# A change to a kernel

A Trainium2 kernel in raw Bass. Each change is traced through the code before it is run; then its result is given, and at the end why.

## The inputs

From the reference program:

~~~python
D_MODEL = 1024
BATCH = 1
SEQ = 2048
DEPTH = 2
CHUNK = 64
D_MIX = D_MODEL
HEAD_DIM = 64
ATT_WIDTH = D_MIX // 2
ATT_HEADS = ATT_WIDTH // HEAD_DIM
ATT_KV_HEADS = ATT_HEADS // 4
ATT_GROUP = ATT_HEADS // ATT_KV_HEADS
KV_WIDTH = ATT_KV_HEADS * HEAD_DIM
WINDOW = 128
WINDOW_CHUNKS = WINDOW // CHUNK
POOL_WIDTH = D_MIX // 4
POOL_WINDOWS = (2, 4, 8, 16)
POOL_GROUPS = len(POOL_WINDOWS)
POOL_GROUP_DIM = POOL_WIDTH // POOL_GROUPS
RET_WIDTH = D_MIX // 4
RET_HEADS = RET_WIDTH // HEAD_DIM
ROPE_BASE = 10000.0
IN_SIZES = (ATT_WIDTH, KV_WIDTH, KV_WIDTH, POOL_WIDTH, RET_WIDTH, RET_WIDTH, RET_WIDTH, RET_WIDTH)
D_IN = sum(IN_SIZES)
IN_SPLITS = [int(s) for s in np.cumsum(IN_SIZES)[:-1]]
N_EXPERTS = 32
N_EXPERT_GROUPS = 8
EXPERTS_PER_GROUP = N_EXPERTS // N_EXPERT_GROUPS
TOP_K = 2
D_EXPERT = D_MODEL // 2
EPS = 1e-6
kernel_name = "hybrid_swa_pool_retention_grouped_moe"
_drawn_inputs = setup_inputs
def setup_inputs(seed: int = 0) -> dict:
    key = jax.random.key(seed)
    ks = jax.random.split(key, 16)
    f32 = jnp.float32
    n = lambda k, shape, sc: jax.random.normal(k, shape, f32) * sc
    return {
        "x": n(ks[0], (BATCH, SEQ, D_MODEL), 1.0),
        "norm_mix": 1.0 + n(ks[1], (DEPTH, D_MODEL), 0.1),
        "w_in": n(ks[2], (DEPTH, D_MODEL, D_IN), D_MODEL ** -0.5),
        "q_norm": 1.0 + n(ks[3], (DEPTH, HEAD_DIM), 0.1),
        "k_norm": 1.0 + n(ks[4], (DEPTH, HEAD_DIM), 0.1),
        "sinks": n(ks[5], (DEPTH, ATT_HEADS), 0.5),
        "pool_w": n(ks[6], (DEPTH, POOL_GROUPS, POOL_GROUP_DIM, POOL_GROUP_DIM), POOL_GROUP_DIM ** -0.5),
        "pool_scale": 1.0 + n(ks[7], (DEPTH, POOL_WIDTH), 0.1),
        "w_out": n(ks[8], (DEPTH, D_MIX, D_MODEL), 0.5 * D_MIX ** -0.5),
        "norm_ffn": 1.0 + n(ks[9], (DEPTH, D_MODEL), 0.1),
        "router_w": n(ks[10], (D_MODEL, N_EXPERTS), D_MODEL ** -0.5),
        "router_b": n(ks[11], (N_EXPERTS,), 0.01),
        "w_gate": n(ks[12], (DEPTH, N_EXPERTS, D_MODEL, D_EXPERT), D_MODEL ** -0.5),
        "w_up": n(ks[13], (DEPTH, N_EXPERTS, D_MODEL, D_EXPERT), D_MODEL ** -0.5),
        "w_down": n(ks[14], (DEPTH, N_EXPERTS, D_EXPERT, D_MODEL), 0.5 * D_EXPERT ** -0.5),
    }
def setup_inputs(seed=0):
    import zlib
    import numpy as np
    out = dict(_drawn_inputs(seed))
    spreads = {}
    factors = {'sinks': 6.636}
    for name, (base, spread) in spreads.items():
        noise = np.random.default_rng([zlib.crc32(name.encode()), seed]).standard_normal(out[name].shape)
        drawn = base * np.exp(spread * noise) if base else spread * noise
        out[name] = __import__('jax').numpy.asarray(drawn.astype(out[name].dtype))
    for name, factor in factors.items():
        out[name] = (out[name] * factor).astype(out[name].dtype)
    return out
~~~

## The kernel

This version passes the check below. Parts that the changes do not touch are left out, as marked.

~~~python
from contextlib import ExitStack
import numpy as np
import concourse.bass as bass
from concourse import mybir
P = 128
SEQ, D, DEPTH = 2048, 1024, 2
TILES = SEQ // P
DC = D // P
DIN = 2048
HD = 64
QW, KVW, UW, RW = 512, 128, 256, 256
Q0, K0, V0 = 0, QW, QW + KVW
# ... lines 13 to 15 left out
NE, DE = 32, 512
FC = DE // P
NT = 168
WIDTHS = (P,) + (NT,) * 3 + (155,) * 3 + (150,) * 3 + (145,) + (140,) * 3 + (135,) * 3 + (130,) + (P,) * 14
# ... lines 20 to 26 left out
GMAX = max(GROUPS)
PIECE = D // 4
# ... lines 29 to 34 stand in the diff
ARENA = 26440
WINDOWS = (2, 4, 8, 16)
F32 = mybir.dt.float32
I32 = mybir.dt.int32
U32 = mybir.dt.uint32
ALU = mybir.AluOpType
ACT = mybir.ActivationFunctionType
X = mybir.AxisListType.X
CONSTS = {}
# ... lines 44 to 51 left out
def constant_arrays():
    c = np.zeros((P, NCONST), np.float64)
    def put(name, a):
        at, n = CONSTS[name]
# ... lines 56 to 71 left out
    put("slot0", np.tile(STRIDE * np.arange(NE), (P, 1)))
# ... lines 73 to 84 left out
    at = (np.arange(SEQ) % P + 1)[:, None]
    scale = np.concatenate([gamma[None] ** at, gamma[None] ** -at * HD ** -0.5], 1)
# ... lines 87 to 113 left out
def program(nc, x, small, w_in, w_out, w_gate, w_up, w_down, consts_d, rot_d, pads_d, out):
    hrows = nc.dram_tensor("hrows", (SEQ + PADS, D), F32).ap()
    table = nc.dram_tensor("table", (NE * STRIDE, 2), I32).ap()
    hpieces, opieces = (t.rearrange("t (a c) -> (t a) c", a=4) for t in (hrows, out))
    ohalves = out.rearrange("t (k c) -> (t k) c", k=2)
    with ExitStack() as ctx:
        def sb(name, cols, dt=F32):
            return ctx.enter_context(nc.sbuf_tensor(name, [P, cols], dt))
        def sem(name):
            return ctx.enter_context(nc.semaphore(name))
        bank = [ctx.enter_context(nc.psum_tensor(f"bank{i}", [P, 512], F32)) for i in range(8)]
        bA, bB, bC, bD, bE, bF, bIP0, bIP1 = bank
        bIP = [bIP0, bIP1]
        cst = sb("cst", NCONST)
        def const(name, p0=0, p1=P):
            at, n = CONSTS[name]
            return cst[p0:p1, at:at + n]
        ident, before, ones, causal = (const(n) for n in ("ident", "before", "ones", "causal"))
# ... lines 132 to 142 left out
        gffn8 = par[:, 572:580]
# ... lines 144 to 146 left out
        tab = sb("tab", NE * GMAX * 2, I32)[:, :].rearrange("p (i g c) -> p i g c", i=NE, g=GMAX)
        quarter = sb("quarter", GMAX, I32)
        tab0 = sb("tab0", 2, I32)
        row0 = sb("row0", 1, I32)
        order = sb("order", 32, I32)
        chosen = sb("chosen", 1, I32)
        keyed = sb("keyed", 32)
        stat = sb("stat", 64)
# ... lines 155 to 160 left out
        def part(phase, n):
            at = used[phase]
            used[phase] = at + n
            assert used[phase] <= ARENA, used
            return arena[:, at:at + n]
        xf, xq = part("mix", D), part("mix", D)
        xr = [part("mix", D) for _ in range(2)]
        hq, hT = part("mix", D), part("mix", D).rearrange("p (d n) -> p d n", d=DC)
        proj = [part("mix", DIN) for _ in range(2)]
        h2n, h2T = part("mix", D), part("mix", D).rearrange("p (d n) -> p d n", d=DC)
        sq, qn, kn = part("mix", 640), part("mix", 512), part("mix", 256)
        rivals = sq[:, 0:256].rearrange("p (g j k) -> p g j k", g=8, j=4)
        keys, hot_keys, ranks, count = sq[:, 0:32], sq[:, 32:96], sq[:, 96:98], sq[:, 98:102]
        rk = part("mix", 512)
        rtmp = part("mix", 1024).rearrange("p (n h d) -> p n h d", n=4, h=8)
        rt = [part("mix", 512).rearrange("p (n h d) -> p n h d", n=2, h=8) for _ in range(2)]
# ... lines 177 to 193 left out
        mixT = part("mix", D).rearrange("p (d n) -> p d n", d=DC)
        es, sc, bi, losses = (part("mix", 32) for _ in range(4))
        r32, oh1, oh2, pick, slots, junk = (part("mix", 32) for _ in range(6))
# ... lines 197 to 202 stand in the diff
        xT_all = [part("moe", DC * 32 * GMAX) for _ in range(2)]
        sgm_all, hTm_all = (part("moe", FC * NT) for _ in range(2))
        rows0 = xg[0][:, 0:D]
        piece = part("moe", NE * GMAX).bitcast(I32).rearrange("p (i g) -> p i g", i=NE)
        consts_full, pad_rows = sem("consts_full"), sem("pad_rows")
        par_full, wout_full = sem("par_full"), sem("wout_full")
        win_scaled = sem("win_scaled")
        win_full = [sem(f"win_full{n}") for n in range(4)]
        win0_full = [sem(f"win0_full{q}") for q in range(4)]
        xr_full, rt_full = ([sem(f"{n}_full{b}") for b in range(2)] for n in ("xr", "rt"))
        xf_full, xq_full = sem("xf_full"), sem("xq_full")
        x_stored, h_stored, table_clear = sem("x_stored"), sem("h_stored"), sem("table_clear")
        w_full = [[sem(f"w_full{g}{b}") for b in range(2)] for g in range(3)]
# ... lines 216 to 221 stand in the diff
        proj_psum, proj_ready = sem("proj_psum"), sem("proj_ready")
        qk_ready, rope_ready, pe_qkrT = sem("qk_ready"), sem("rope_ready"), sem("pe_qkrT")
        qkT_ready, rT_ready, pe_scores = sem("qkT_ready"), sem("rT_ready"), sem("pe_scores")
        neg_max, exp_done, probs_ready = sem("neg_max"), sem("exp_done"), sem("probs_ready")
        inner_ready, pe_h2T, h2T_ready, pe_router = sem("inner_ready"), sem("pe_h2T"), sem("h2T_ready"), sem("pe_router")
        pe_ykv, kvd_read, ysq_ready, z_ready = sem("pe_ykv"), sem("kvd_read"), sem("ysq_ready"), sem("z_ready")
        exp_gate, silu_ready, yc_ready = sem("exp_gate"), sem("silu_ready"), sem("yc_ready")
        pe_pT, pT_ready, maps_ready, pe_fold, fold_ready = sem("pe_pT"), sem("pT_ready"), sem("maps_ready"), sem("pe_fold"), sem("fold_ready")
# ... lines 230 to 233 left out
        hq_full, pe_parts, h2T_half, r2_ready, sumsq_2, h2n_ready = sem("hq_full"), sem("pe_parts"), sem("h2T_half"), sem("r2_ready"), sem("sumsq_2"), sem("h2n_ready")
# ... lines 235 to 241 left out
        x_turned, xT_ready = sem("x_turned"), sem("xT_ready")
        y_turned, y_scaled = sem("y_turned"), sem("y_scaled")
# ... lines 244 to 252 left out
        def xT_at(b, w):
            return xT_all[b].rearrange("p (n w) -> p n w", n=DC)[:, :, 0:w]
# ... lines 255 to 263 left out
        def wait_alone(e, s, value):
            e.wait_ge(s, value)
            e.sem_inc(passed, 1)
# ... lines 267 to 271 left out
        def experts(run):
            for i in range(NE):
                run(i, i // 2, i % 2, WIDTHS[i])
# ... lines 275 to 278 left out
        def read_rounds(e, l):
            wait_alone(e, rounds_ready, l + 1)
            return e.value_load(rounds[0:1, 0:1], min_val=1, max_val=ROUNDS)
        def rows(t):
            return bass.ds(t * P, P)
        @block.sync
        def _(e):
# ... lines 286 to 288 left out
            with e.Fori(0, DEPTH) as l:
# ... lines 290 to 320 left out
                with e.If(l > 0):
                    load_par()
                    wait_alone(e, x_adds, h0 * 2 + 1)
                    load_pieces(0)
                    load_x(xf, xf_full, 0)
                def rest():
                    load_win(3, 0, DC, win_full[3])
                    e.dma_start(wout[:, :, :], w_out[bass.ds(l, 1)].rearrange(
# ... lines 329 to 337 stand in the diff
                    t0 = l * TILES + s
                    wait_alone(e, x_new, t0 * 2)
                    e.dma_start(out[rows(s - 1), :], xr[1 - b]).then_inc(x_stored, 16)
                    if s < TILES - 1:
                        wait_alone(e, h2T_ready if s > 1 else hT_ready, t0 - 1 if s > 1 else t0 + 1)
                        wait_alone(e, x_stored, t0 * 16)
                        for a in range(4):
                            e.dma_start(hq[32 * a:32 * a + 32, :].rearrange("p (g c) -> p g c", g=4),
                                        out[rows(s - 1), PIECE * a:PIECE * a + PIECE].rearrange("(g s) c -> s g c", g=4)).then_inc(hq_full, 16)
# ... lines 347 to 359 stand in the diff
                        e.dma_start(rt[b].rearrange("p n h d -> p (n h d)"), rot_d[rows(s), :]).then_inc(rt_full[b], 16)
                        if has_next(s):
                            wait_alone(e, sumsq_f, t0 + 1)
# ... lines 363 to 365 left out
                        if tail:
                            wait_alone(e, x_stored, (t0 - 1) * 16)
# ... lines 368 to 372 left out
                def load_weights(i, b, n=None):
                    for g in range(2):
                        for k, w in enumerate((w_gate, w_up)):
                            src = w[bass.ds(l, 1), bass.ds(i, 1), :, :].rearrange("o u (p d) f -> p (o u d) f", d=DC)
                            e.dma_start(wexp[:, b, g, k * 2048:(k + 1) * 2048].rearrange("p (d f) -> p d f", d=4),
                                        src[:, 4 * g:4 * g + 4, :]).then_inc(w_full[g][b], 16)
                    if n is not None:
                        wait_alone(e, down_done, n + 1)
                    for k in range(2):
                        src = w_down[bass.ds(l, 1), bass.ds(i, 1), k * 256:(k + 1) * 256, :]
                        e.dma_start(wexp[:, b, 2, k * 2048:(k + 1) * 2048].rearrange("p (f c) -> p f c", f=2),
                                    src.rearrange("o u (f p) c -> p (o u f) c", p=P)).then_inc(w_full[2][b], 16)
# ... lines 385 to 396 left out
                R = read_rounds(e, l)
                with e.Fori(0, R) as r:
                    h = e.snap(halves)
                    wait_alone(e, x_adds, h * 2 + 1)
                    def expert(i, half, b, w):
                        n = h * 2 + i
                        wait_alone(e, gu_done, n * 2 + 2)
                        if i == 0:
                            first = e.value_load(order[0:1, 0:1], min_val=0, max_val=NE - 1)
                            slot = e.snap(first * STRIDE + r * w)
                            with e.If(r > 0):
                                load_table0(slot)
                        if i < NE - 1:
                            following = e.value_load(order[0:1, i + 1:i + 2], min_val=0, max_val=NE - 1)
                            load_table(i + 1, e.snap(following * STRIDE + r * WIDTHS[i + 1]), tab_full[(i + 1) % 4])
                        if i == 0:
# ... lines 413 to 419 stand in the diff
                    e.reg_add(halves, halves, NE // 2)
            wait_alone(e, x_adds, e.snap(halves) * 2 + 1)
# ... lines 422 to 428 stand in the diff
            for k in range(2):
                e.memset(v0w[k], 0.0)
# ... lines 431 to 437 left out
            e.tensor_copy(tab[:, :, :, 0], const("spare").unsqueeze(1).to_broadcast([P, NE, GMAX]))
            e.drain()
            halves = e.alloc_register("pool_halves")
# ... lines 441 to 446 stand in the diff
                    o = 1 - b
                    if back:
# ... lines 449 to 452 left out
                    if front:
# ... lines 454 to 456 left out
                        dst = rk.rearrange("p (h k d) -> p h k d", h=8, k=2)
# ... lines 458 to 490 left out
                        for ph, total in ((slice(0, 64), sums), (slice(64, P), sums2)):
# ... lines 492 to 495 left out
                            e.tensor_tensor(dT[b][ph], total[ph, :, 16:],
                                            const("per_window", ph.start, ph.stop).unsqueeze(2).to_broadcast([64, 2, P]), ALU.mult)
                        e.drain()
                        e.tensor_tensor(dT[b], dT[b], uT[:, :, 16:], ALU.subtract).then_inc(pool_ready, 1)
# ... lines 500 to 505 stand in the diff
                            e.indirect_dma_start(
                                table, bass.IndirectOffsetOnAxis(ap=sloti[b][:, k:k + 1].bitcast(U32), axis=0),
                                pay[b][:, 2 * k:2 * k + 2], None).then_inc(slots_written, 16)
                        wait_alone(e, slots_written, (t0 - 1) * 32)
                        e.nop().then_inc(slots_free, 1)
                steps(e, step)
# ... lines 512 to 519 stand in the diff
                        e.tensor_tensor(piece[:, i, 0:GROUPS[i]], tab[:, i, 0:GROUPS[i], 0], quarter[:, 0:GROUPS[i]], ALU.add)
                        if i == NE - 1:
                            for k in range(2):
                                e.tensor_scalar(piece[:, i, GMAX - 2 + k:GMAX - 1 + k], tab[:, i, GMAX - 1, 0:1], 0.5, float(k), ALU.mult, ALU.add)
# ... lines 524 to 538 stand in the diff
                        if i >= 2:
                            wait_alone(e, x_turned, h * 2 + i - 1)
                        for g in range(GATHERS[i]):
                            e.indirect_dma_start(xg[b][:, g * PIECE:(g + 1) * PIECE], None, hpieces, bass.IndirectOffsetOnAxis(
                                ap=piece[:, i, g:g + 1].bitcast(U32), axis=0)).then_inc(gathered[b], 16)
                    def add(i, b, w):
                        done = turn * TURN_PARTS + sum(PARTS[:i])
                        if i == NE - 1:
                            for k in range(2):
                                wait_alone(e, y_scaled, done + k + 1)
                                e.indirect_dma_start(ohalves, bass.IndirectOffsetOnAxis(
# ... lines 550 to 555 stand in the diff
                                                 ysb[b][:, 0:D], None, compute_op=ALU.add).then_inc(added, 16)
                        else:
# ... lines 558 to 562 left out
                        wait_alone(e, added, (turn * TURN_ADDS + sum(ADDS[:i + 1])) * 16)
                        e.nop().then_inc(x_adds, 1)
                    def expert(i, half, b, w):
                        gather(i, b, w)
                        if i >= 2:
                            add(i - 2, b, WIDTHS[i - 2])
# ... lines 569 to 574 left out
        def _(e):
            halves = e.alloc_register("act_halves")
            e.reg_mov(halves, 0)
            turns = e.alloc_register("act_turns")
# ... lines 579 to 581 left out
            with e.Fori(0, DEPTH) as l:
# ... lines 583 to 603 left out
                def step(s, b, front, back, tail):
# ... lines 605 to 626 left out
                    if back:
                        e.wait_ge(neg_max, t0)
                        for k in range(2):
                            for g in range(4):
                                n = 4 * k + g
                                a(pr[:, k, g], (bC, bD)[k][:, g * P:(g + 1) * P], ACT.Exp, bias=stat[:, 16 + n:17 + n],
                                  scale=1.0, accum_out=stat[:, 24 + n:25 + n])
# ... lines 634 to 642 left out
                    def router():
# ... lines 644 to 647 left out
                        a(es, bA[:, 256:288], ACT.Exp, scale=stat[:, 1:2]).then_inc(exp_router, 1)
                    def sumsq_new(s, o):
                        e.wait_ge(x_new, (l * TILES + s) * 2)
                        a(squares, xr[o], ACT.Square, accum_out=stat[:, 4:5]).then_inc(sumsq_2, 1)
                    def h2T_in():
                        e.wait_ge(pe_h2T, l * 2 + s - TILES + 1)
                        a(h2T[:, 4:8], bB[:, :].rearrange("p (d n) -> p d n", d=4), ACT.Copy).then_inc(h2T_half, 1)
                    if tail and not back:
# ... lines 656 to 661 stand in the diff
                            a(ysq[:, k], (bE, bF)[k][:, 256:384].rearrange("p (h e) -> p h e", h=2), ACT.Square)
                        e.drain().then_inc(ysq_ready, 1)
                    if front:
# ... lines 665 to 667 left out
                        a(rfb, bA[:, 384:512], ACT.Copy).then_inc(rfb_ready, 1)
# ... lines 669 to 678 left out
                    if front:
                        e.wait_ge(proj_psum, t0 * 4 + 4)
                        a(proj[b][:, 1536:2048], bIP1[:, :], ACT.Copy, scale=rf[b]).then_inc(proj_ready, 1)
                    if back:
                        e.wait_ge(pe_pv, t0)
# ... lines 684 to 703 stand in the diff
                                if k == 0:
                                    e.wait_ge(down_half, turn * TURN_ROWS + sum(BY_ROWS[:i + 1]))
                                else:
                                    e.wait_ge(down_done, h * 2 + i + 3)
                                a(ysb[b][:, 512 * k:512 * k + 512], (bF, bIP0)[k][:, :], ACT.Copy,
                                  scale=weight.bitcast(F32)).then_inc(y_scaled, 1)
                            e.drain().then_inc(y_turned, 1)
# ... lines 711 to 715 left out
                    def expert(i, half, b, w):
                        n = h * 2 + i
                        sgm = at_width(sgm_all, w)
                        if i > 0:
                            y_scale(i - 1, 1 - b)
                        e.wait_ge(gu_done, n * 2 + 5)
                        a(sgm[:, 0:2], bC[:, 0:3 * w].rearrange("p (k n) -> p k n", n=w)[:, 0::2], ACT.Silu).then_inc(silu_done, 1)
                        a(sgm[:, 2], gu_at(2, 0, w), ACT.Silu).then_inc(silu_done, 1)
                        e.wait_ge(gu_done, n * 2 + 6)
                        a(sgm[:, 3], gu_at(3, 0, w), ACT.Silu).then_inc(silu_done, 1)
# ... lines 726 to 730 left out
        def _(e):
# ... lines 732 to 757 left out
            def bc(ap, shape):
                return ap.to_broadcast(shape)
# ... lines 760 to 764 left out
            with e.Fori(0, DEPTH) as l:
# ... lines 766 to 769 left out
                v.tensor_copy(base[:, :], const("slot0"))
# ... lines 771 to 776 left out
                e.wait_ge(x_adds, e.snap(halves) * 2 + 1)
                hT_of(0)
                norm_front(l, 0, 0)
                def norm_2(s, o):
                    t0 = l * TILES + s
# ... lines 782 to 789 stand in the diff
                def add_x(s, o, k):
                    e.wait_ge(pe_oproj, (l * TILES + s - 1) * 2 + k + 1)
# ... lines 792 to 794 left out
                    v.tensor_tensor(xr[o][:, cols], xr[o][:, cols], bIP[k][:, :], ALU.add).then_inc(x_new, 1)
                def step(s, b, front, back, tail):
# ... lines 797 to 831 left out
                        e.drain().then_inc(neg_max, 1)
                    if tail and s != TILES:
# ... lines 834 to 839 stand in the diff
                        e.wait_ge(exp_gate, t0)
                        v.tensor_scalar(eg, eg, 1.0, None, ALU.add)
# ... lines 842 to 844 left out
                        v.tensor_tensor(sg, eg, proj[o][:, RG0:RG0 + RW], ALU.mult).then_inc(silu_ready, 1)
# ... lines 846 to 967 left out
                def place(l, s, b, bank=bE):
# ... lines 969 to 972 left out
                    v.tensor_copy(pay[b][:, :].rearrange("p (k c) -> p k c", k=2)[:, :, 0], tok[:, :])
                    e.drain()
# ... lines 975 to 980 stand in the diff
                    v.tensor_tensor_reduce(junk, oh2, slots, 1.0, 0.0, ALU.mult, ALU.add, slotf[:, 1:2])
# ... lines 982 to 987 stand in the diff
                    v.scalar_tensor_tensor(out=r32, in0=junk, scalar=32.0, in1=const("place32"), op0=ALU.mult, op1=ALU.add)
# ... lines 989 to 991 left out
                    v.scalar_tensor_tensor(out=junk, in0=r32, scalar=ranks[:, 0:1], in1=const("place32"),
# ... lines 993 to 999 stand in the diff
                    v.tensor_copy(chosen[:, :], ranks[:, 1:2]).then_inc(chosen_ready, 1)
                v.tensor_scalar(tok[:, :], bc(const("token"), [P, 2]), 4.0, None, ALU.mult)
                e.drain()
                steps(e, step)
                v.tensor_tensor(base[:, :], base[:, :], const("slot0"), ALU.subtract)
# ... lines 1005 to 1013 left out
                for k, what in enumerate((ranks[:, 0:1], const("token"))):
# ... lines 1015 to 1020 stand in the diff
                e.drain()
                v.tensor_tensor(junk, junk, const("per_width"), ALU.mult)
# ... lines 1023 to 1028 left out
                e.drain()
                v.tensor_reduce(count[:, 1:2], junk[:, 0:ROUNDS], X, ALU.add)
# ... lines 1031 to 1037 stand in the diff
                        xT = xT_at(b, w)
                        e.wait_ge(gathered[b], (turn * LANE_GATHERS[b] + lane_gathers_to(i)) * 16)
# ... lines 1040 to 1047 left out
                        v.tensor_tensor(xT, xT, bc(gffn8.unsqueeze(2), [P, DC, w]), ALU.mult).then_inc(xT_ready, 1)
                    def y_turn(i, n, b, w):
# ... lines 1050 to 1053 left out
                        for k, bk in enumerate((bF, bIP0, bIP1)):
                            m = 3 if k < 2 else 2
# ... lines 1056 to 1066 stand in the diff
                        if i >= 1 and not BY_ROWS[i - 1]:
                            y_turn(i - 1, n - 1, 1 - b, WIDTHS[i - 1])
                        e.wait_ge(silu_done, n * 3 + 1)
                        v.tensor_tensor(hTm[:, 0], sgm[:, 0], gu_at(0, 1, w), ALU.mult).then_inc(hid_ready, 1)
                        e.wait_ge(silu_done, n * 3 + 2)
                        v.tensor_tensor(hTm[:, 1:3], sgm[:, 1:3], bD[:, 0:3 * w].rearrange("p (k n) -> p k n", n=w)[:, 0::2],
                                        ALU.mult).then_inc(hid_ready, 1)
                        e.wait_ge(silu_done, n * 3 + 3)
                        v.tensor_tensor(hTm[:, 3], sgm[:, 3], gu_at(3, 1, w), ALU.mult).then_inc(hid_ready, 1)
                        if i < NE - 1:
                            x_in(i + 1, n + 1, 1 - b, WIDTHS[i + 1])
# ... lines 1078 to 1081 left out
        def _(e):
            halves = e.alloc_register("pe_halves")
            e.reg_mov(halves, 0)
            turns = e.alloc_register("pe_turns")
            e.reg_mov(turns, 0)
            mm = nc.tensor.matmul
# ... lines 1088 to 1090 left out
            with e.Fori(0, DEPTH) as l:
                e.wait_ge(y_turned, e.snap(halves) * 2 + 1)
                e.wait_ge(par_full, (l + 1) * 16)
                def step(s, b, front, back, tail):
# ... lines 1095 to 1196 left out
                    if back:
                        e.wait_ge(qkT_ready, t0)
                        for g in range(2):
                            for c in range(2):
                                for a in range(2):
                                    ph = slice(64 * a, 64 * a + 64)
                                    q = qT[ph, g, c].rearrange("p j n -> p (j n)")
                                    at = (2 * g + c) * P
                                    dst = (bC, bD)[a]
# ... lines 1206 to 1225 left out
                        project(t0 - 1, b, 1, (4, DC))
                    if tail and not back:
# ... lines 1228 to 1233 stand in the diff
                    if tail and s != TILES:
                        router_parts()
# ... lines 1236 to 1272 left out
                    if back:
# ... lines 1274 to 1276 left out
                        for g in range(2):
                            for c in range(2):
                                for a in range(2):
                                    ph = slice(64 * a, 64 * a + 64)
                                    val = (v0w[o] if c == 0 else proj[o][:, V0:V0 + KVW])[:, 64 * g:64 * g + 64]
                                    dst = bF[ph, :].rearrange("p (j n) -> p j n", j=4)[:, 2 * g:2 * g + 2, 64 * c:64 * c + 64]
# ... lines 1283 to 1295 left out
                    elif s == TILES:
# ... lines 1297 to 1299 left out
                        router_fold()
                        project(t0, o, 1, (2, DC))
# ... lines 1302 to 1326 stand in the diff
                        start = d == 0 and k == 0 and f != 1
                        return mm(gu_at(f, k, w), lhs, xT[:, d, 0:w], start=start, stop=(d == DC - 1), skip_group_check=True)
                    def expert(i, half, b, w):
                        n = h * 2 + i
                        hTm = at_width(hTm_all, w)
                        e.wait_ge(xT_ready, n + 1)
                        if i == 0:
                            wait_alone(e, xT_part, turn + 1)
                        wait_alone(e, w_full[0][b], (h + half + 1) * 32)
                        for d in range(4):
                            for k in range(2):
                                for f in range(FC):
                                    hidden(b, f, k, d, w)
                        wait_alone(e, w_full[1][b], (h + half + 1) * 32)
                        for f in range(FC):
                            for k in range(2):
                                for d in range(4, DC):
                                    j = hidden(b, f, k, d, w)
                            if f >= 2:
                                j.then_inc(gu_done, 1)
                        e.wait_ge(y_turned, n + 1)
                        wait_alone(e, w_full[2][b], (h + half + 1) * 32)
                        if BY_ROWS[i]:
                            for f, k in ((0, 0), (1, 0), (0, 1), (1, 1), (2, 0), (3, 0), (2, 1), (3, 1)):
                                if k == 0 and f != 2:
                                    wait_alone(e, hid_ready, n * 3 + (1, 2, 2, 3)[f])
                                columns = wexp[:, b, 2, f * D:f * D + D].rearrange("p (d a j) -> p a d j", d=DC, a=4)
                                j = mm((bF, bIP0)[k][:, :], hTm[:, f, 0:w], columns[:, 2 * k:2 * k + 2], start=(f == 0), stop=(f == FC - 1))
                                if f == FC - 1:
                                    j.then_inc(down_done if k else down_half, 1)
                            return
                        for f in range(FC):
                            if f != 2:
                                wait_alone(e, hid_ready, n * 3 + (1, 2, 2, 3)[f])
                            for d in range(DC):
                                lhs = wexp[:, b, 2, f * D + d * P:f * D + d * P + P]
# ... lines 1363 to 1369 stand in the diff
def kernel(**inputs):
    import concourse.bacc as bacc
# ... lines 1372 to 1376 left out
    arrays.update((name, by_quarters(inputs[name], 2)) for name in ("w_gate", "w_up"))
# ... lines 1378 to 1386 left out
~~~

## The check

Each version is built for the chip and then run in the instruction-level simulator with its race detector on. The run must end, and the outputs must be finite and agree with the reference within bounds. A version can fail by a data race, a semaphore race, a deadlock, NaN or inf, wrong values, a read of memory that it has not written, or a refusal by the build. The simulator fills memory that was never written with NaN and refuses most reads of bytes that still belong to an earlier tile.

## Change 1, to the kernel above

~~~diff
--- before.py
+++ after.py
@@ -29,6 +29,7 @@
 ROUNDS = -(-SEQ // NT)
 STRIDE = ROUNDS * NT
 PADS = 512
+PAD_STORES = 2 * (PADS // P) + 2
 EPS = 1e-6
 BIG = 1e30
 FIRST = 4096
@@ -197,6 +198,9 @@
         g2, g2n = part("mix", 16).rearrange("p (g k) -> p g k", g=8), part("mix", 16).rearrange("p (g k) -> p g k", g=8)
         g8 = [part("mix", 8) for _ in range(6)]
         slotf = part("mix", 2)
+        first_hot, first_pick, first_at = part("mix", 32), part("mix", 32), part("mix", 2)
+        spots = [rt[0].rearrange("p n h d -> p (n h d)")[:, P * k:P * k + P] for k in range(2)]
+        by_column = [proj[0][:, D * k:D * k + D] for k in range(2)]
         sloti = [sb(f"sloti{b}", 2, I32) for b in range(2)]
         pay = [sb(f"pay{b}", 4, I32) for b in range(2)]
         xg, ysb = ([part("moe", GMAX * PIECE) for _ in range(2)] for _ in range(2))
@@ -216,6 +220,7 @@
         tab_full = [sem(f"tab_full{j}") for j in range(4)]
         slots_written, added = sem("slots_written"), sem("added")
         gathered = [sem(f"gathered{b}") for b in range(2)]
+        early_in, spots_ready, pe_numbers, columns_ready = sem("early_in"), sem("spots_ready"), sem("pe_numbers"), sem("columns_ready")
         tab0_in, rows0_in, chosen_ready, down_half = sem("tab0_in"), sem("rows0_in"), sem("chosen_ready"), sem("down_half")
         pe_rows0, xT_part = sem("pe_rows0"), sem("xT_part")
         sumsq_f, rf_ready, hT_ready = sem("sumsq_f"), sem("rf_ready"), sem("hT_ready")
@@ -329,9 +334,10 @@
                         "o (d p) c -> p (o d) c", p=P)).then_inc(wout_full, 16)
                     with e.If(l == 0):
                         wait_alone(e, x_adds, 1)
-                        for k in range(PADS // P):
+                        for k in range(-2, PADS // P):
                             e.dma_start(hrows[SEQ + k * P:SEQ + (k + 1) * P, :], h2n).then_inc(pad_rows, 16)
-                            e.dma_start(out[SEQ + k * P:SEQ + (k + 1) * P, :], h2n).then_inc(pad_rows, 16)
+                            if k >= 0:
+                                e.dma_start(out[SEQ + k * P:SEQ + (k + 1) * P, :], h2n).then_inc(pad_rows, 16)
                     e.dma_start(table.rearrange("(p n) k -> p (n k)", p=P),
                                 pads_d.rearrange("(p n) k -> p (n k)", p=P)).then_inc(table_clear, 16)
                 def store_x(s, b):
@@ -347,13 +353,18 @@
                 def step(s, b, front, back, tail):
                     t0 = l * TILES + s
                     if s == TILES:
+                        wait_alone(e, slots_written, (t0 - 2) * 32)
+                        wait_alone(e, chosen_ready, l + 1)
+                        chosen0 = e.value_load(chosen[0:1, 0:1], min_val=0, max_val=NE - 1)
+                        e.dma_start(tab[:, 0, 0, :], table[bass.ds(e.snap(chosen0 * STRIDE), P), :]).then_inc(early_in, 16)
                         wait_alone(e, proj_psum, (l + 1) * TILES * 4)
-                        wait_alone(e, chosen_ready, l + 1)
-                        load_weights(e.value_load(chosen[0:1, 0:1], min_val=0, max_val=NE - 1), 0)
+                        load_weights(chosen0, 0)
                         store_x(TILES - 1, 1 - b)
                     if tail:
                         wait_alone(e, h2n_ready, t0 - 1)
-                        e.dma_start(hrows[rows(s - 2), :], h2n).then_inc(h_stored, 16)
+                        if s == TILES:
+                            wait_alone(e, rows0_in, h0 // (NE // 2) * 16 + 16)
+                        e.dma_start(hrows[rows(s - 2), :], h2n if s <= TILES else hq).then_inc(h_stored, 16)
                     if front:
                         if tail:
                             wait_alone(e, rope_ready, t0 - 1)
@@ -413,7 +424,6 @@
                             with e.If(r > 0):
                                 wait_alone(e, down_done, n + 1)
                                 load_weights(first, b)
-                            wait_alone(e, x_turned, h * 2 + 1)
                         else:
                             load_weights(e.value_load(order[0:1, i:i + 1], min_val=0, max_val=NE - 1), b, n)
                     experts(expert)
@@ -422,7 +432,7 @@
             e.wait_ge(x_stored, DEPTH * TILES * 16)
             e.wait_ge(h_stored, DEPTH * TILES * 16)
             e.wait_ge(table_clear, DEPTH * 16)
-            e.wait_ge(pad_rows, PADS // P * 32)
+            e.wait_ge(pad_rows, PAD_STORES * 16)
         @block.gpsimd
         def _(e):
             e.memset(h2n, 0.0)
@@ -441,6 +451,11 @@
             e.reg_mov(halves, 0)
             turns = e.alloc_register("pool_turns")
             e.reg_mov(turns, 0)
+            def fetch_rows(slots0):
+                e.tensor_scalar(row0[:, :], slots0, 0.25, None, ALU.mult)
+                e.drain()
+                e.indirect_dma_start(rows0, None, hrows, bass.IndirectOffsetOnAxis(
+                    ap=row0[:, 0:1].bitcast(U32), axis=0)).then_inc(rows0_in, 16)
             with e.Fori(0, DEPTH) as l:
                 def step(s, b, front, back, tail):
                     t0 = l * TILES + s
@@ -500,6 +515,11 @@
                         e.drain()
                     if isinstance(s, int) and s == 1:
                         wait_alone(e, table_clear, (l + 1) * 16)
+                    if s == TILES:
+                        wait_alone(e, early_in, (l + 1) * 16)
+                        wait_alone(e, h_stored, (t0 - 2) * 16)
+                        wait_alone(e, sumsq_f, (l + 1) * TILES)
+                        fetch_rows(tab[:, 0, 0, 0:1])
                     if tail:
                         wait_alone(e, slots_ready, t0 - 1)
                         for k in range(2):
@@ -512,8 +532,8 @@
                 R = read_rounds(e, l)
                 wait_alone(e, h_stored, (l + 1) * TILES * 16)
                 wait_alone(e, x_stored, (l + 1) * TILES * 16)
-                e.wait_ge(pad_rows, PADS // P * 32)
-                with e.Fori(0, R):
+                e.wait_ge(pad_rows, PAD_STORES * 16)
+                with e.Fori(0, R) as r:
                     h = e.snap(halves)
                     turn = e.snap(turns)
                     def pieces(i):
@@ -524,15 +544,11 @@
                         elif BY_ROWS[i]:
                             e.tensor_scalar(piece[:, i, GMAX - 1:GMAX], tab[:, i, GMAX - 1, 0:1], 0.25, None, ALU.mult)
                         e.drain()
-                    def gather_rows(turn):
-                        wait_alone(e, tab0_in, turn * 16 + 16)
-                        e.tensor_scalar(row0[:, :], tab0[:, 0:1], 0.25, None, ALU.mult)
-                        e.drain()
-                        e.indirect_dma_start(rows0, None, hrows, bass.IndirectOffsetOnAxis(
-                            ap=row0[:, 0:1].bitcast(U32), axis=0)).then_inc(rows0_in, 16)
                     def gather(i, b, w):
                         if i == 0:
-                            gather_rows(turn)
+                            with e.If(r > 0):
+                                wait_alone(e, tab0_in, turn * 16 + 16)
+                                fetch_rows(tab0[:, 0:1])
                             return
                         wait_alone(e, tab_full[i % 4], (turn * tables_to(NE - 4 + i % 4) + tables_to(i)) * 16)
                         pieces(i)
@@ -550,6 +566,11 @@
                                     ap=piece[:, i, GMAX - 2 + k:GMAX - 1 + k].bitcast(U32), axis=0), ysb[b][:, 512 * k:512 * k + 512], None,
                                     compute_op=ALU.add).then_inc(added, 16)
                         elif BY_ROWS[i]:
+                            if i == 0:
+                                wait_alone(e, tab0_in, turn * 16 + 16)
+                                wait_alone(e, rows0_in, turn * 16 + 16)
+                                e.tensor_scalar(row0[:, :], tab0[:, 0:1], 0.25, None, ALU.mult)
+                                e.drain()
                             wait_alone(e, y_scaled, done + 2)
                             row = row0[:, 0:1] if i == 0 else piece[:, i, GMAX - 1:GMAX]
                             e.indirect_dma_start(out, bass.IndirectOffsetOnAxis(ap=row.bitcast(U32), axis=0),
@@ -656,6 +677,11 @@
                         h2T_in()
                     if tail and s != TILES:
                         router()
+                    if tail and not back:
+                        own = xr[1 - TILES % 2]
+                        a(by_column[1].rearrange("p (d a i) -> p a d i", a=4, d=DC), own.rearrange("p (a d i) -> p a d i", a=4, d=DC),
+                          ACT.Copy, scale=stat[:, 5:6]).then_inc(columns_ready, 1)
+                        a(hq, own, ACT.Copy, scale=stat[:, 5:6]).then_inc(h2n_ready, 1)
                     if back:
                         e.wait_ge(pe_ykv, t0)
                         for k in range(2):
@@ -684,20 +710,31 @@
                         a(mixT[:, 0:4].rearrange("p j n -> p (j n)"), bF[:, :], ACT.Copy).then_inc(attn_ready, 1)
                         if s == TILES:
                             router()
+                            e.wait_ge(h2n_ready, t0 - 1)
+                            a(by_column[0].rearrange("p (d a i) -> p a d i", a=4, d=DC), h2n.rearrange("p (a d i) -> p a d i", a=4, d=DC),
+                              ACT.Copy).then_inc(columns_ready, 1)
                         if s != TILES - 1:
                             sumsq_new(s, o)
                 steps(e, step)
+                def rows0_in_columns(turn):
+                    e.wait_ge(pe_rows0, turn + 1)
+                    for d in range(4, DC):
+                        a(xT_at(0, P)[:, d], bD[:, (d - 4) * P:(d - 3) * P], ACT.Copy, scale=gffn8[:, d:d + 1])
+                    e.drain().then_inc(xT_part, 1)
+                rows0_in_columns(e.snap(turns))
                 R = read_rounds(e, l)
-                with e.Fori(0, R):
+                wait_alone(e, h_stored, (l + 1) * TILES * 16)
+                wait_alone(e, x_stored, (l + 1) * TILES * 16)
+                with e.Fori(0, R) as r:
                     h = e.snap(halves)
                     turn = e.snap(turns)
-                    e.wait_ge(pe_rows0, turn + 1)
-                    for d in range(4, DC):
-                        a(xT_at(0, P)[:, d], bB[:, (d - 4) * P:(d - 3) * P], ACT.Copy, scale=gffn8[:, d:d + 1])
-                    e.drain().then_inc(xT_part, 1)
+                    with e.If(r > 0):
+                        rows0_in_columns(turn)
                     def y_scale(i, b):
                         if BY_ROWS[i]:
                             weight = tab0[:, 1:2] if i == 0 else tab[:, i, GMAX - 1, 1:2]
+                            if i == 0:
+                                wait_alone(e, tab0_in, turn * 16 + 16)
                             if i >= 2:
                                 e.wait_ge(x_adds, h * 2 + i)
                             for k in range(2):
@@ -782,8 +819,10 @@
                     e.wait_ge(sumsq_2, t0)
                     rstd(stat[:, 5:6], stat[:, 4:5], D)
                     v.tensor_scalar(stat[:, 1:2], stat[:, 5:6], -1.0, None, ALU.mult).then_inc(r2_ready, 1)
+                    if s == TILES:
+                        return
                     if isinstance(s, int) and s == 1:
-                        e.wait_ge(pad_rows, PADS // P * 32)
+                        e.wait_ge(pad_rows, PAD_STORES * 16)
                     else:
                         e.wait_ge(h_stored, (t0 - 1) * 16)
                     v.tensor_scalar(h2n, xr[o], stat[:, 5:6], None, ALU.mult).then_inc(h2n_ready, 1)
@@ -834,6 +873,8 @@
                         h2T_in()
                         if not back:
                             norm_2(TILES, 1 - TILES % 2)
+                            e.wait_ge(pe_numbers, l + 1)
+                            spot(0)
                     if s == TILES:
                         add_x(TILES - 1, b, 1)
                     if back:
@@ -975,6 +1016,8 @@
                     e.wait_ge(pe_rank, t0 - 1)
                     v.tensor_tensor(slots, bank[:, 384:416], base[:, :], ALU.add)
                     e.drain()
+                    if s == TILES + 1:
+                        spot(1)
                     v.tensor_tensor(base[:, :], bank[:, 416:448], base[:, :], ALU.add)
                     v.tensor_tensor_reduce(junk, oh1, slots, 1.0, 0.0, ALU.mult, ALU.add, slotf[:, 0:1])
                     e.drain()
@@ -982,6 +1025,14 @@
                     e.drain().then_inc(rank_read, 1)
                     v.tensor_copy(sloti[b][:, :], slotf).then_inc(slots_ready, 1)
                     v.tensor_scalar(tok[:, :], tok[:, :], float(4 * P), None, ALU.add)
+                def spot(k):
+                    v.tensor_tensor(first_pick, first_hot, pick, ALU.mult)
+                    e.drain()
+                    v.scalar_tensor_tensor(out=r32, in0=slots, scalar=1.0, in1=first_pick, op0=ALU.add, op1=ALU.mult)
+                    e.drain()
+                    v.tensor_reduce(first_at[:, 1:2], r32, X, ALU.add)
+                    e.drain()
+                    v.tensor_scalar(spots[k], bF[:, 0:P], first_at[:, 0:1], first_at[:, 1:2], ALU.add, ALU.is_equal).then_inc(spots_ready, 1)
                 def choose():
                     v.tensor_tensor(junk, const("slot0"), base[:, :], ALU.subtract)
                     e.drain()
@@ -993,7 +1044,9 @@
                                            op0=ALU.is_equal, op1=ALU.mult)
                     v.scalar_tensor_tensor(out=keyed[:, :], in0=r32, scalar=ranks[:, 0:1], in1=const("first"),
                                            op0=ALU.is_equal, op1=ALU.mult)
-                    e.drain()
+                    v.tensor_scalar(first_hot, r32, ranks[:, 0:1], None, ALU.is_equal)
+                    e.drain()
+                    v.tensor_tensor_reduce(r32, first_hot, const("slot0"), 1.0, 0.0, ALU.mult, ALU.add, first_at[:, 0:1])
                     v.tensor_reduce(ranks[:, 1:2], junk, X, ALU.add)
                     v.tensor_tensor(keyed[:, :], keyed[:, :], const("keys"), ALU.add)
                     e.drain()
@@ -1015,6 +1068,13 @@
                     v.scalar_tensor_tensor(out=hot_keys[:, 32 * k:32 * k + 32], in0=const("place32"), scalar=ranks[:, 1:2],
                                            in1=bc(what, [P, 32]), op0=ALU.is_equal, op1=ALU.mult)
                 e.drain().then_inc(keys_ready, 1)
+                def rows0_in_columns(turn):
+                    xT0 = xT_at(0, P)
+                    e.wait_ge(pe_rows0, turn + 1)
+                    v.tensor_tensor(xT0[:, 0:4], bC[:, :].rearrange("p (d n) -> p d n", d=4),
+                                    bc(gffn8[:, 0:4].unsqueeze(2), [P, 4, P]), ALU.mult).then_inc(xT_ready, 1)
+                    e.drain().then_inc(x_turned, 1)
+                rows0_in_columns(e.snap(turns))
                 e.wait_ge(pe_order, l + 1)
                 v.tensor_copy(order[:, :], bB[:, 32:64])
                 v.tensor_scalar(junk, bB[:, 0:32], 1.0 / 32, None, ALU.mult)
@@ -1031,7 +1091,8 @@
                 e.drain()
                 v.tensor_copy(rounds[:, :], count[:, 1:2]).then_inc(rounds_ready, 1)
                 R = read_rounds(e, l)
-                with e.Fori(0, R):
+                wait_alone(e, h_stored, (l + 1) * TILES * 16)
+                with e.Fori(0, R) as r:
                     h = e.snap(halves)
                     turn = e.snap(turns)
                     def x_in(i, n, b, w):
@@ -1056,11 +1117,8 @@
                             y = ysb[b][:, 0:g * PIECE].rearrange("p (g d r) -> p d g r", g=g, d=DC)
                             v.transpose(y[:, 3 * k:3 * k + m], windows(bk, 0, m, w, w))
                         e.drain().then_inc(y_turned, 1)
-                    xT0 = xT_at(0, P)
-                    e.wait_ge(pe_rows0, turn + 1)
-                    v.tensor_tensor(xT0[:, 0:4], bA[:, :].rearrange("p (d n) -> p d n", d=4),
-                                    bc(gffn8[:, 0:4].unsqueeze(2), [P, 4, P]), ALU.mult).then_inc(xT_ready, 1)
-                    e.drain().then_inc(x_turned, 1)
+                    with e.If(r > 0):
+                        rows0_in_columns(turn)
                     def expert(i, half, b, w):
                         n = h * 2 + i
                         sgm, hTm = at_width(sgm_all, w), at_width(hTm_all, w)
@@ -1228,6 +1286,7 @@
                         e.wait_ge(x_new, (t0 - 1) * 2)
                         e.wait_ge(kvd_read, t0 - 1)
                         h2T_turn(b)
+                        mm(bF[:, 0:P], ones, causal, start=True, stop=True).then_inc(pe_numbers, 1)
                     chunk(1)
                     if first:
                         fold(1)
@@ -1302,25 +1361,32 @@
                         rank(t0)
                     elif tail:
                         if not back:
+                            rows_turn(e.snap(turns))
+                            add_spots(0)
                             e.wait_ge(rank_read, t0 - 1)
                             rank(t0)
+                            add_spots(1).then_inc(pe_rows0, 1)
+                def rows_turn(turn):
+                    wait_alone(e, rows0_in, turn * 16 + 16)
+                    for d in range(DC):
+                        dst = (bC, bD)[d // 4][:, d % 4 * P:d % 4 * P + P]
+                        for a in range(4):
+                            at = a * PIECE + d * 32
+                            j = mm(dst[32 * a:32 * a + 32], rows0[:, at:at + 32], ident, start=(d % 4 == 0), stop=True,
+                                   skip_group_check=True)
+                    return j
+                def add_spots(k):
+                    e.wait_ge(columns_ready, l * 2 + k + 1)
+                    e.wait_ge(spots_ready, l * 2 + k + 1)
+                    for d in range(DC):
+                        j = mm((bC, bD)[d // 4][:, d % 4 * P:d % 4 * P + P], by_column[k][:, d * P:d * P + P], spots[k], start=False, stop=True, skip_group_check=True)
+                    return j
                 steps(e, step)
                 e.wait_ge(keys_ready, l + 1)
                 mm(bB[:, 0:64], ones, hot_keys[:, :], start=True, stop=True).then_inc(pe_order, 1)
-                R = read_rounds(e, l)
                 e.wait_ge(x_new, (l + 1) * TILES * 2)
                 wait_alone(e, rank_read, (l + 1) * TILES + 1)
-                with e.Fori(0, R):
-                    h = e.snap(halves)
-                    turn = e.snap(turns)
-                    e.wait_ge(y_turned, h * 2 + 1)
-                    wait_alone(e, rows0_in, turn * 16 + 16)
-                    for d in range(DC):
-                        dst = (bA, bB)[d // 4][:, d % 4 * P:d % 4 * P + P]
-                        for a in range(4):
-                            at = a * PIECE + d * 32
-                            j = mm(dst[32 * a:32 * a + 32], rows0[:, at:at + 32], ident, start=True, stop=True)
-                    j.then_inc(pe_rows0, 1)
+                def turn_of(h, turn):
                     def hidden(b, f, k, d, w):
                         xT = xT_at(b, w)
                         lhs = wexp[:, b, d // 4, k * 2048 + d % 4 * 512 + f * P:k * 2048 + d % 4 * 512 + f * P + P]
@@ -1363,7 +1429,18 @@
                                 dst = (bF, bIP0, bIP1)[d // 3][:, (d % 3) * w:(d % 3) * w + w]
                                 j = mm(dst, lhs, hTm[:, f, 0:w], start=(f == 0 and d % 3 == 0), stop=(f == FC - 1), skip_group_check=True)
                         j.then_inc(down_done, 1)
-                    experts(expert)
+                    return expert
+                turn_of(e.snap(halves), e.snap(turns))(0, 0, 0, WIDTHS[0])
+                R = read_rounds(e, l)
+                with e.Fori(0, R) as r:
+                    h, turn = e.snap(halves), e.snap(turns)
+                    expert = turn_of(h, turn)
+                    with e.If(r > 0):
+                        e.wait_ge(y_turned, h * 2 + 1)
+                        rows_turn(turn).then_inc(pe_rows0, 1)
+                        expert(0, 0, 0, WIDTHS[0])
+                    for i in range(1, NE):
+                        expert(i, i // 2, i % 2, WIDTHS[i])
                     e.reg_add(halves, halves, NE // 2)
                     e.reg_add(turns, turns, 1)
 _SMALL = ["norm_mix", "norm_ffn", "q_norm", "k_norm", "sinks", "pool_w", "pool_scale", "router_w", "router_b"]
~~~

### Trace

1. Hunks in order.
 - `PAD_STORES` = 2*4+2 = 10.
 - New mix parts `first_hot`, `first_pick`, `first_at` (66 columns). Views `spots` on `rt[0]` and `by_column` on `proj[0]`.
 - Four new semaphores.
 - Sync: two more zero stores to `hrows`; an early table read into `tab[:, 0, 0, :]`; a `rows0_in` wait before tile 14's row store; tile 15 stored from `hq`; one `x_turned` wait removed.
 - Pool: `fetch_rows` at s == 16, then only for r > 0; `row0` rebuilt in `add(0)`.
 - ACT: fills `by_column` and `hq`; column copies now read bD.
 - DVE: `norm_2(TILES)` returns early; `spot`, `first_hot`; column copies read bC.
 - PE: numbers into bF; `rows_turn` and `add_spots` into bC/bD; expert 0 before the rounds are read.

2. Pad count. `range(-2, 4)` makes 6 stores to `hrows` and 4 to `out`, so 10*16 = 160 = `PAD_STORES * 16`. The extra two give rows 1792..2047 zeros. Later stores there come from an `h2n` written after DVE's `pad_rows` wait, so they are ordered.

3. Arena overlap. From the mix parts: xf 0, xq 1024, xr 2048 and 3072, hq 4096, hT 5120, proj[0] 6144, proj[1] 8192, h2n 10240, h2T 11264. With GMAX 6 (168 rows in groups of 32; the GROUPS line is left out): xg 0 and 1536, ysb 3072 and 4608, xT 6144 and 7680, sgm 9216, hTm 9888..10560, piece 10560..10752. So `rows0` lies on xf, xT[0] on both `by_column` views, and hTm reaches into h2n. The total of the mix parts cannot be formed, as several are left out.

4. Does the early gather into `rows0` destroy an xf still needed? Pool waits `sumsq_f, (l + 1) * TILES`, the same kind of release sync uses before refilling xf (`sumsq_f, t0 + 1`). For l = 0 that is 16, tile 15's squares. xf is free.

5. Table read against pool's scatters. At s = 16, l = 0, t0 = 16. Sync waits `slots_written` 14*32, tiles 0..13. Pool waits `early_in` before scattering tile 14, so the read has finished first. For l = 1, `early_in` 32 and t0 = 32 work the same way.

6. `hrows` gather against row stores. Pool waits `h_stored` 14*16, tiles 0..13. Sync holds tile 14's store on `rows0_in`, h0 // 16 * 16 + 16 = 16; after R rounds h0 = 16R, so 16R+16, matching R earlier gathers. Is that a cycle? Fetch needs `early_in`, issued by sync at the head of the same step, and tile 13's store from step 15. `chosen_ready` was already awaited by sync in that step; the place where `choose` is called is left out. Nothing printed sends DVE's choice back to tile 14's store. No cycle shows.

7. `h2n_ready` now has two incrementers. DVE reaches l*16+15; ACT awaits that value (`t0 - 1` at s = 16) before its own increment at s = 17, making l*16+16. Sync then stores `hq`. DVE's next increments come in the next layer, behind `x_adds`, and the MoE loop waits for the row stores. The increments are ordered.

8. Who writes `stat[:, 5:6]` before ACT scales by it? `norm_2(TILES)` does the rstd before its return and raises `r2_ready` on the following write of stat 1. ACT calls `router()` first, whose exponential uses `stat[:, 1:2]`; its wait line is left out, but that read needs the same release. Does another reader still hold `hq`? Its last load is for s = 14 (`s < TILES - 1`), and router results for tile 15 precede the write.

9. `by_column` on `proj[0]`. At s = 16 the back stage uses `proj[1]` (o = 1) and `v0w[1]` for the older chunk. ACT writes `by_column[0]` after `pe_pv` for tile 15, so PE's step 15 matmuls are complete, as matmuls finish in order. `proj[0]` has no printed reader left.

10. `spot` arithmetic. `first_at[:, 0]` = slot0 of the chosen expert; `first_at[:, 1]` = (slot+1) if the token goes there, else 0. bF holds column sums of `causal`; if that is ones for k <= n, column n is n+1 (its definition is left out), so equality picks n = rank. A rank of 128 or more matches nothing; a zero never equals n+1+slot0. At s = 17 `spot(0)` runs before tile 15's router, so `slots` and `pick` are still tile 14's; `spot(1)` sits in `place` after the drain of the new slots.

11. bF. The numbers matmul follows `x_new (t0-1)*2` = all 32 for l = 0, hence tile 15's output projection, hence ACT's `mixT` read of bF. DVE waits `pe_numbers`. The down projection touches bF only after `hid_ready`, long past `spot(1)`.

12. PSUM accumulation. `rows_turn` uses start only at d % 4 == 0, for each a. On the Trainium skill's PSUM page a starting matmul clears the bits of its bank and 32-partition quadrant; so columns d = 1..3 find clear bits and overwrite, and `add_spots` with start=False then adds on set bits. Trip d = 0: four quadrants cleared, columns 0..127 set; d = 3: columns 384..511; d = 4 begins bD. Layout: h2n column a*256+d*32+i goes to d*128+a*32+i, output partition 32a+i, as `rows0[:, at:at + 32]` gives. Unwritten slots hold pad rows, zeros.

13. Waits of `add_spots`: `columns_ready` and `spots_ready` at l*2+k+1. ACT raises them at s = 16 then 17; DVE raises spot(0), which needs `pe_numbers`, issued earlier on PE, then spot(1) after `rank(t0)`. PE issues `add_spots(0)`, `rank`, `add_spots(1)` in that order. No cycle. `pe_rows0` rides on the final matmul, so xT[0] overwrites `by_column` only afterwards.

14. PE runs expert 0 before the rounds are read. The removed `read_rounds` had ordered PE behind DVE's read of `bB[:, 0:64]`. Does expert 0 write bB? Printed gate reads use bC and bD, three widths each, eight tiles in all, so two more lie in a third bank; its mapping is left out. The retained `rank_read` wait fits bE, the default rank bank. For bC and bD, `xT_ready` and `xT_part` follow both copies out. No printed line puts expert 0 in bB.

15. MoE writes against mix stores. ACT waits `h_stored` and `x_stored` before sgm and ysb; DVE waits `h_stored` before hTm; pool waits both before xg[1] and piece. DVE's ysb writes for expert 1 sit behind pool's gather, so behind `x_stored`.

16. The removed `x_turned` wait in sync. Weights for expert 1 follow `read_rounds`; DVE raises `rounds_ready` after `rows0_in_columns` and after `pe_order`, so all PE mix reads are complete. Later rounds have `x_adds` and `gu_done`.

17. `tab0` and `row0`. ACT's weight read gained `tab0_in, turn * 16 + 16`; `add(0)` waits `tab0_in` and `rows0_in` before rewriting `row0`, then drains. For r = 0 the scatter thus uses the full list, tiles 14 and 15 included. For r = 1 `fetch_rows` comes after the former turn's `added` waits.

18. Middle and last rounds. For r > 0 PE waits `y_turned h*2+1` before bC/bD are rewritten, covering all 32 former experts; pe_rows0, xT_ready, x_turned and xT_part each rise once per turn in either branch.

19. Weighing. No fault is met on the printed lines. The riskiest new access is `rows_turn` and its early gather into xf and bC/bD, closed by `sumsq_f, (l + 1) * TILES`, `rows0_in` and `x_new`. What remains is the hidden third gate bank and the hidden `causal`. The forecast is a pass.

Verdict before the run: it passes the check (chance of passing: 75 in 100).

### Result

The version passed the check.

## Why change 1 passed

A near version failed with a data race:

~~~text
RaceCondition: Single-core race (core 0)
READ(tab0) without proper synchronization with prior op WRITE(tab0) that updates tab0_in to 16, but this READ only waited on tab0_in >= 0. The prior op is SDMA packets on HWDGE queue of SP (qSPDynamicHW) engines 0,1,2,3,4,5,6,7,8,9,10,11,12,13,14,15 (#228 on engine 0).
Prior Instruction I-1067 :  SP DMACopy out=[dt.int32@tab0_set:[[2, 128], [1, 2]], R64[SP_bcreg0_lo:SP_bcreg0_hi]] in=[dt.int32@table_set:R[SP_tmp_1065][[2, 128], [1, 2]], R64[SP_bcreg0_lo:SP_bcreg0_hi]] queue=qSPDynamicHW mode=Copy oob_is_err=True cce_op=AluOpType.bypass single_packet=False ant_dge_precooked=True  update:S[tab0_in]+=16
[cut]
~~~

From that version to this one:

~~~diff
--- before.py
+++ after.py
@@ -734,4 +734,6 @@
                         if BY_ROWS[i]:
                             weight = tab0[:, 1:2] if i == 0 else tab[:, i, GMAX - 1, 1:2]
+                            if i == 0:
+                                wait_alone(e, tab0_in, turn * 16 + 16)
                             if i >= 2:
                                 e.wait_ge(x_adds, h * 2 + i)
~~~

The weakest place is ACT's read of expert 0's weight, `tab0[:, 1:2]`. In the passing kernel before the change, pool's `gather_rows` waited `tab0_in, turn * 16 + 16` before fetching `rows0`. `rows0_in` then released PE, and `pe_rows0` released ACT, so the table load reached `y_scale(0)` through that chain.

The change feeds the first round's fetch from `tab[:, 0, 0, 0:1]`, guarded by `early_in`. For r = 0 `rows0_in` no longer implies that `tab0` has landed. The new line `wait_alone(e, tab0_in, turn * 16 + 16)` in `y_scale` restores the order; for turn 0 it asks for 16.

The near version lacks exactly that `if i == 0:` wait. Its message names a read of `tab0` that "only waited on tab0_in >= 0" while SP's load brings `tab0_in` to 16. The part shown does not name the reading instruction; it is ACT's `scale=weight.bitcast(F32)`, since only that wait differs. Pool's own reads in `add(0)` and for r > 0 have their `tab0_in` waits in both versions.

The rule comes from the code and the message, and the Trainium skill's DMA page agrees: only the full 16 on the semaphore means all data has landed.

On a chip. No chip run of this version is shown, and a pass in the simulator leaves that open.

The trace in hindsight. The forecast was right. Step 17 decided it: it names the `tab0_in` wait that ACT's weight read gained, though it does not say which chain the change cut, and step 19 ranks another access as riskiest.

Step 2 is false: "Later stores there come from an `h2n`". Rows 1792..2047 are tiles 14 and 15; tile 15 is stored from `hq` (`h2n if s <= TILES else hq`).

Steps 3, 6, 8, 10 and 14 rest partly on left-out lines: GMAX, `choose`'s call, the router's wait, `causal` and the third gate bank. The simulator pass settles these for this check: no race, deadlock or wrong value came of them.

To carry over. When a gather's index source is moved to an earlier table read, list every other reader of the old table that was ordered only through that gather's semaphore, and check that each has its own wait on the old table's load or another chain of waits that leads back to it.
